# A change to a kernel

A Trainium2 kernel in Tile. Each change is traced through the code before it is run; then its result is given, and at the end why.

## The inputs

From the reference program:

~~~python
D_MODEL = 1024
BATCH = 1
SEQ = 1024
DEPTH = 2
D_MIX = D_MODEL
N_MIXERS = 4
D_GROUP = D_MIX // N_MIXERS
MLA_HEADS = 4
MLA_Q_RANK = D_MODEL // 4
MLA_KV_RANK = D_MODEL // 8
MLA_NOPE = 64
MLA_ROPE = 32
MLA_V = D_GROUP // MLA_HEADS
ROPE_THETA = 10000.0
CONV_WIDTH = 3
CONV_CH = D_GROUP
POOL_WINDOWS = (2, 4, 8, 16)
POOL_GROUPS = len(POOL_WINDOWS)
POOL_CH = D_GROUP // POOL_GROUPS
SWA_HEADS = 4
SWA_KV_HEADS = 2
SWA_HEAD_DIM = D_GROUP // SWA_HEADS
SWA_WINDOW = 128
BLOCK = 128
D_FF = -(-8 * D_MODEL // (3 * 256)) * 256
RMS_EPS = 1e-6
IN_SPLITS = (MLA_Q_RANK, MLA_KV_RANK, MLA_ROPE,
             CONV_CH, CONV_CH, CONV_CH,
             D_GROUP,
             SWA_HEADS * SWA_HEAD_DIM,
             SWA_KV_HEADS * SWA_HEAD_DIM,
             SWA_KV_HEADS * SWA_HEAD_DIM)
D_IN = sum(IN_SPLITS)
kernel_name = "hybrid_parallel_mla_conv_pool_swa"
_drawn_inputs = setup_inputs
def setup_inputs(seed: int = 0) -> dict:
    key = jax.random.key(seed)
    ks = jax.random.split(key, 17)
    f32 = jnp.float32
    def dense(k, shape, fan_in):
        return jax.random.normal(k, shape, f32) * fan_in ** -0.5
    def gain(k, shape):
        return 1.0 + 0.05 * jax.random.normal(k, shape, f32)
    return {
        "x": jax.random.normal(ks[0], (BATCH, SEQ, D_MODEL), f32),
        "attn_norm": gain(ks[1], (DEPTH, D_MODEL)),
        "w_in": dense(ks[2], (DEPTH, D_MODEL, D_IN), D_MODEL),
        "mla_q_norm": gain(ks[3], (DEPTH, MLA_Q_RANK)),
        "w_uq": dense(ks[4], (DEPTH, MLA_Q_RANK, MLA_HEADS * (MLA_NOPE + MLA_ROPE)), MLA_Q_RANK),
        "mla_kv_norm": gain(ks[5], (DEPTH, MLA_KV_RANK)),
        "w_ukv": dense(ks[6], (DEPTH, MLA_KV_RANK, MLA_HEADS * (MLA_NOPE + MLA_V)), MLA_KV_RANK),
        "conv_w": dense(ks[7], (DEPTH, CONV_WIDTH, CONV_CH), CONV_WIDTH),
        "pool_w": dense(ks[8], (DEPTH, POOL_GROUPS, POOL_CH, POOL_CH), POOL_CH),
        "pool_scale": gain(ks[9], (DEPTH, D_GROUP)),
        "swa_sinks": 0.5 * jax.random.normal(ks[10], (DEPTH, SWA_HEADS), f32),
        "mix_norm": gain(ks[11], (DEPTH, D_MIX)),
        "w_o": dense(ks[12], (DEPTH, D_MIX, D_MODEL), D_MIX),
        "ffn_norm": gain(ks[13], (DEPTH, D_MODEL)),
        "w_gate_up": dense(ks[14], (DEPTH, D_MODEL, 2 * D_FF), D_MODEL),
        "w_down": dense(ks[15], (DEPTH, D_FF, D_MODEL), D_FF),
        "final_norm": gain(ks[16], (D_MODEL,)),
    }
def setup_inputs(seed=0):
    import zlib
    import numpy as np
    out = dict(_drawn_inputs(seed))
    spreads = {}
    factors = {'mla_q_norm': 2.682}
    for name, (base, spread) in spreads.items():
        noise = np.random.default_rng([zlib.crc32(name.encode()), seed]).standard_normal(out[name].shape)
        drawn = base * np.exp(spread * noise) if base else spread * noise
        out[name] = __import__('jax').numpy.asarray(drawn.astype(out[name].dtype))
    for name, factor in factors.items():
        out[name] = (out[name] * factor).astype(out[name].dtype)
    return out
~~~

## The kernel

This version passes the check below. Parts that the changes do not touch are left out, as marked.

~~~python
import math
from collections import deque
from contextlib import ExitStack
import numpy as np
import concourse.bass as bass
import concourse.tile as tile
from concourse import mybir
from concourse._compat import with_exitstack
F32 = mybir.dt.float32
F32R = mybir.dt.float32r
AF = mybir.ActivationFunctionType
ALU = mybir.AluOpType
AX = mybir.AxisListType
P = 128
D = 1024
S = 1024
L = 2
HT = 512
NK = D // P
DFF = 2816
NFF = DFF // P
HEADS = 4
EPS = 1e-6
NEG = -1e30
POOL_W = (2, 4, 8, 16)
B11, B21, B22, N1, N2, T3, T4, B12 = range(8)
HALVES = (1, 0)
OUT_PARTS = tuple((d, t) for d in range(NK) for t in HALVES)
N_U = 47
NSP = 3
NG = NFF // 2
NPL = 3
PC_ATTN, PC_FFN, PC_MIX, PC_QN, PC_KVN, PC_CONV, PC_PS, PC_SINK = 0, 8, 16, 24, 26, 27, 33, 35
PC_N = 39
CC_ID, CC_E, CC_TRI, CC_SWA, CC_FIX, CC_INVW = 0, 128, 256, 768, 1792, 1824
CC_N = 1826
class Slots:
    def __init__(self, pool, n):
        self.pool = pool
        self.places = deque(range(n))
        self.halves = {F32: deque(), F32R: deque()}
        self.cur = [None] * n
        self.dt = [None] * n
    def pair(self, dt):
        i = self.places.popleft()
        self.cur[i] = self.pool.tile([P, 2, HT], dt, name=f"u{i}", tag=f"u{i}", bufs=1)
        self.dt[i] = dt
        return 2 * i
    def half(self, dt):
        h = self.halves[dt]
        if h:
            return h.popleft()
        i = self.pair(dt)
        h.append(i + 1)
        return i
    def free(self, i):
        h = self.halves[self.dt[i // 2]]
        if i ^ 1 in h:
            h.remove(i ^ 1)
            self.places.append(i // 2)
        else:
            h.append(i)
    def free_pair(self, i):
        self.places.append(i // 2)
class View:
    def __init__(self, slots, dt):
        self.s, self.dt = slots, dt
        self.free, self.free_pair = slots.free, slots.free_pair
    def half(self):
        return self.s.half(self.dt)
    def pair(self):
        return self.s.pair(self.dt)
    def ap(self, i):
        assert self.s.dt[i // 2] == self.dt
        return self.s.cur[i // 2][:, i % 2, :]
    def ap2(self, i):
        assert self.s.dt[i // 2] == self.dt and i % 2 == 0
        return self.s.cur[i // 2].rearrange("p a b -> p (a b)")
@with_exitstack
def trunk_kernel(ctx: ExitStack, tc: tile.TileContext, ins, out):
    nc = tc.nc
    act, dve, pe, pool, sp = nc.scalar, nc.vector, nc.tensor, nc.gpsimd, nc.sync
    cpool = ctx.enter_context(tc.tile_pool(name="const", bufs=1))
    wpool = ctx.enter_context(tc.tile_pool(name="w", bufs=2))
    tpool = ctx.enter_context(tc.tile_pool(name="tmp", bufs=6))
    spool = ctx.enter_context(tc.tile_pool(name="small", bufs=16))
    psum = ctx.enter_context(tc.tile_pool(name="ps", bufs=1, space=bass.MemoryType.PSUM))
    dpool = ctx.enter_context(tc.tile_pool(name="dram", bufs=1, space=bass.MemoryType.DRAM))
    slots = Slots(ctx.enter_context(tc.tile_pool(name="slots", bufs=1)), N_U)
    R, F = View(slots, F32R), View(slots, F32)
    def rd(ap):
        return ap.bitcast(F32)
    par = cpool.tile([P, L * PC_N + NK], F32, name="par")
    pool.dma_start(par, ins["params"])
    cst = cpool.tile([P, CC_N], F32, name="cst")
    ident = cst[:, CC_ID : CC_ID + P]
    ones = cpool.tile([P, P], F32, name="ones")
    dve.memset(ones, 1.0)
    ones_r = cpool.tile([P, P], F32R, name="ones_r")
    dve.tensor_copy(ones_r, ones)
    e_r = cpool.tile([P, P], F32R, name="e_r")
    nsink = cpool.tile([P, L * 4], F32, name="nsink")
    nffn = cpool.tile([P, L * NK], F32, name="nffn")
    act.preload_act_table_set("natural_log_exp_and_others")
    xs = dpool.tile([NK, P, S], F32, name="xs")
    xp = dpool.tile([NSP, P, S], F32, name="xp")
    xr = dpool.tile([NK, P, S], F32, name="xr")
    ad = [dpool.tile([P, NG * HT], F32, name=f"ad{n}") for n in range(7)]
    qd = dpool.tile([4, P, NK // 2 * NG * P], F32, name="qd")
    def dn_sums(l):
        n = HT // 2
        for c in range(0, NK // 2 * NG * P, n):
# ... lines 113 to 117 left out
            b11, b12, b21, b22 = (v[:, k] for k in range(4))
            for k, (o, u) in enumerate(((b22, b21), (b21, b11), (b11, b22), (b12, b11))):
                pool.tensor_tensor(out=o, in0=o, in1=u, op=ALU.add)
                if k % 2:
                    yield
            sp.dma_start(qd[:, :, cols].rearrange("b p n -> p b n"), v)
            F.free_pair(i)
    PS_BUFS = {"mm": 2, "s": 3, "t": 2, "pv": 1}
# ... lines 126 to 133 left out
    def ps(tag):
        if tag in turns:
            turns[tag].rotate(-1)
            tag = turns[tag][-1]
        return psum.tile([P, HT], F32, name=f"ps_{tag}", tag=tag, bufs=PS_BUFS[tag])
    def tmp(tag="te"):
        return tpool.tile([P, HT], F32, name=tag, tag=tag, bufs={"te": 2, "tn": 3, "tp": 3}[tag])
    def small(n):
        return spool.tile([P, n], F32, name=f"sm{n}", tag=f"sm{n}", bufs=16 if n < 16 else 2)
    ring = deque()
    def ring_next():
        if len(ring) == 2:
            ring_drop()
        ring.append((R.pair(), R.pair()))
        return ring[-1]
    def ring_drop():
        for i in ring.popleft():
            R.free_pair(i)
    def weights(src, n):
        if n > 2 * P:
            s = F.pair()
            raw = F.ap2(s)
            sp.dma_start(raw[:, :n], src)
            hi, lo = (R.ap2(i) for i in ring_next())
            F.free_pair(s)
        else:
            raw = wpool.tile([P, 2 * P], F32, name="vraw", tag="vraw")
            sp.dma_start(raw[:, :n], src)
            hi = wpool.tile([P, 2 * P], F32R, name="vhi", tag="vhi")
            lo = wpool.tile([P, 2 * P], F32R, name="vlo", tag="vlo")
        act.copy(hi[:, :n], raw[:, :n])
        dve.tensor_tensor(out=lo[:, :n], in0=raw[:, :n], in1=rd(hi[:, :n]), op=ALU.subtract)
        return hi, lo
    def rope_weights(l):
        s = F.half()
        raw = F.ap(s)
        sp.dma_start(raw, ins["w_kr"][l])
        w = R.ap2(ring_next()[0])
        F.free(s)
        rv = raw.rearrange("p (k c) -> p k c", k=NK)
        wv = w.rearrange("p (k h c) -> p k h c", k=NK, h=2)
        act.copy(wv[:, :, 0], rv)
        dve.tensor_tensor(out=wv[:, :, 1], in0=rv, in1=rd(wv[:, :, 0]), op=ALU.subtract)
        return w
    stream, fetched = deque(), deque()
    def expect(f, *args):
        stream.append((f, args))
    def expect_layer(l):
        for m in (2, 3, 0, 4, 5, 6, 1, 13, 14, 10, 11, 12, None, 7, 8, 9):
            if m is None:
                expect(rope_weights, l)
            else:
                expect(weights, ins["w_in"][l, m], 2 * HT)
        for d in range(NK):
            expect(weights, ins["w_o"][l, d, :, 2 * P :], 6 * P)
    def ahead():
        if stream and not fetched:
            f, args = stream.popleft()
            fetched.append(f(*args))
    def take():
        ahead()
        return fetched.popleft()
    def weights_slots(src, m, n):
        s = F.pair()
        raw = F.ap2(s)
        sp.dma_start(raw[:, : m * n].rearrange("p (m n) -> p m n", m=m), src)
        h, l = R.pair(), R.pair()
        F.free_pair(s)
        hi, lo = R.ap2(h)[:, : m * n], R.ap2(l)[:, : m * n]
        act.copy(hi, raw[:, : m * n])
        dve.tensor_tensor(out=lo, in0=raw[:, : m * n], in1=rd(hi), op=ALU.subtract)
        return h, l
    def mm3(o, terms, start=True, stop=True, again=False):
        n = len(terms)
        for k, (wh, wl, rh, rl) in enumerate(terms):
            for i, (w, r) in enumerate(((wh, rh), (wh, rl), (wl, rh))):
                pe.matmul(
                    o,
                    w,
                    r,
                    start=start and k == 0 and i == 0,
                    stop=stop and k == n - 1 and i == 2,
                    skip_group_check=again,
                )
    def split(hi, lo, f, gain=None):
        if gain is None:
            act.copy(hi, f)
            dve.tensor_tensor(out=lo, in0=f, in1=rd(hi), op=ALU.subtract)
        else:
            act.activation(hi, f, AF.Copy, scale=gain)
            dve.scalar_tensor_tensor(
                out=lo, in0=f, scalar=gain, in1=rd(hi), op0=ALU.mult, op1=ALU.subtract
            )
    def half_split(f, gain=None):
        h, l = R.half(), R.half()
        split(R.ap(h), R.ap(l), f, gain)
        return h, l
    whole = slice(0, HT)
    class SumSq:
        def __init__(self, n):
            self.n = n
            self.acc = [None, None]
            self.done = {}
            self.hl = {}
        def add(self, t, f, cols=whole):
            e = EPS * self.n / P
            m = self.done[t, cols.start] = self.done.get((t, cols.start), 0) + 1
            if self.acc[t] is None:
                self.acc[t] = F.half()
            a = F.ap(self.acc[t])[:, cols]
            if m == 1:
                act.activation(a, f, AF.Square)
                if self.n == P:
                    dve.tensor_scalar(out=a, in0=a, scalar1=e, scalar2=None, op0=ALU.add)
                return
            q = tmp("tn")[:, cols]
            act.activation(q, f, AF.Square)
            if m == self.n // P:
                dve.scalar_tensor_tensor(
                    out=a, in0=q, scalar=e, in1=a, op0=ALU.add, op1=ALU.add
                )
            else:
                dve.tensor_tensor(out=a, in0=a, in1=q, op=ALU.add)
        def parts(self, t, eng=pool):
            a, (h, lo) = F.ap(self.acc[t]), (R.half(), R.half())
            self.hl[t] = h, lo
            act.copy(R.ap(h), a)
            eng.tensor_tensor(out=R.ap(lo), in0=a, in1=rd(R.ap(h)), op=ALU.subtract)
        def rnorm(self, t, cols=whole, tag="t"):
            a, n = F.ap(self.acc[t])[:, cols], self.n
            p = ps(tag)[:, cols]
            if t in self.hl:
                for i, s in enumerate(self.hl[t]):
                    pe.matmul(p, ones_r, R.ap(s), start=i == 0, stop=i == 1)
                    R.free(s)
            else:
                pe.matmul(p, ones, a, start=True, stop=True)
            r0, q = tmp("tn")[:, cols], tmp("tn")[:, cols]
            act.activation(r0, p, AF.Ln, scale=1.0 / n)
            act.activation(r0, r0, AF.Exp, scale=-0.5)
            act.activation(q, r0, AF.Square)
            dve.scalar_tensor_tensor(
                out=q, in0=p, scalar=-0.5 / n, in1=q, op0=ALU.mult, op1=ALU.mult
            )
            dve.scalar_tensor_tensor(out=a, in0=q, scalar=1.5, in1=r0, op0=ALU.add, op1=ALU.mult)
            return self.acc[t]
    def mul_to(o, a, b):
        dve.tensor_tensor(out=o, in0=a, in1=b, op=ALU.mult)
    def pcol(l, c, rows=slice(0, P)):
        return par[rows, l * PC_N + c : l * PC_N + c + 1]
    hd = slice(0, 64)
    tl = slice(64, 128)
    x_in = ins["xT"]
    ss = SumSq(D)
    hh = [[None, None] for _ in range(NK)]
    xf = [[None, None] for _ in range(NK)]
    ratt = [None, None]
    def enter(t):
        for k in range(NK):
            s = xf[k][t] = F.half()
            sp.dma_start(F.ap(s), x_in[k, :, t * HT : (t + 1) * HT])
            hh[k][t] = half_split(F.ap(s), pcol(0, PC_ATTN + k))
    def enter_norm(t):
        for k in range(NK):
            ss.add(t, F.ap(xf[k][t]))
            F.free(xf[k][t])
        ratt[t] = ss.rnorm(t)
    def finish(x, t, cols):
        for d in range(NK):
            a = F.ap(x[d][t])[:, cols]
            g = par[:, L * PC_N + d : L * PC_N + d + 1]
            dve.scalar_tensor_tensor(
                out=a, in0=a, scalar=g, in1=F.ap(ratt[t])[:, cols], op0=ALU.mult, op1=ALU.mult
            )
            o = out[d, :, t * HT : (t + 1) * HT]
            sp.dma_start(o[:, cols], a)
    last_silu = None
    for l in range(L):
# ... lines 312 to 329 left out
        def project():
            w = take()
            pp = [proj(w, t) for t in range(2)]
            ahead()
            return pp
        def r_of(t):
            return F.ap(ratt[t])
        y = {}
        def ytiles(g):
            y[g] = [[F.half() for _ in range(2)] for _ in range(2)]
# ... lines 340 to 411 left out
        def swa_unit(g, i):
# ... lines 413 to 492 left out
            if i % 2:
                pyv = py.rearrange("p (i h q) -> p i h q", i=2, h=2)
                tt = tmp("tn")
                for h, rows in ((0, hd), (1, tl)):
                    tv = tt[rows, 0:256].rearrange("p (i q) -> p i q", i=2)
                    o = F.ap(y["d"][g][t])[rows, (b - 1) * P : (b + 1) * P]
                    act.copy(tv, pyv[tl, :, h, :])
                    dve.tensor_tensor(
                        out=o.rearrange("p (i q) -> p i q", i=2),
# ... lines 502 to 506 left out
        def swa_some(n):
            for _ in range(n):
                if units and qs[2 * units[0][0]][1] is not None:
                    g, i = units.popleft()
                    swa_unit(g, i)
                    if i == NK - 1:
                        for h in range(2):
                            for t in range(2):
                                R.free(qs[2 * g + h][t])
                        for n2 in range(2):
                            R.free_pair(kk[g][n2])
                            R.free(vs[g][n2])
        group_sq = {}
        def group_sums(g):
            sg = group_sq[g] = SumSq(2 * P)
            for t in range(2):
                for c in range(2):
                    sg.add(t, F.ap(y[g][c][t]))
                sg.parts(t)
        def group_scale(g):
            sg = group_sq[g]
            for t in range(2):
                r = sg.rnorm(t)
                for c in range(2):
                    a = F.ap(y[g][c][t])
                    mul_to(a, a, F.ap(r))
                F.free(r)
        mixed = {}
        def group_split(g, t):
            for c in range(2):
                s = y[g][c][t]
                order = "abcd".index(g)
                mixed[g, c, t] = half_split(F.ap(s), pcol(l, PC_MIX + 2 * order + c))
                F.free(s)
        y["b"] = [None, None]
        def conv(ct):
            z = F.pair()
            pp = project()
            for t in range(2):
                mul_to(F.ap(z + t), pp[t], r_of(t))
            yield
            pp = project()
            for t in range(2):
                f = tmp()
                mul_to(f, pp[t], r_of(t))
                mul_to(F.ap(z + t), F.ap(z + t), f)
            ac = F.pair()
            zf, af = F.ap2(z), F.ap2(ac)
            c = PC_CONV + ct
            act.activation(af, zf, AF.Copy, scale=pcol(l, c + 4))
            for lag, tap in ((1, c + 2), (2, c)):
                dve.scalar_tensor_tensor(
                    out=af[:, lag:],
                    in0=zf[:, : S - lag],
                    scalar=pcol(l, tap),
                    in1=af[:, lag:],
                    op0=ALU.mult,
                    op1=ALU.add,
                )
            F.free_pair(z)
            yield
            pp = project()
            for t in range(2):
                f = tmp()
                mul_to(f, pp[t], r_of(t))
                mul_to(F.ap(ac + t), F.ap(ac + t), f)
            y["b"][ct] = [ac, ac + 1]
            yield
# ... lines 575 to 579 left out
        raw = wpool.tile([P, 2 * P], F32, name="vraw", tag="vraw")
# ... lines 581 to 584 left out
        for ct in range(2):
# ... lines 586 to 591 left out
            def lagged(o, i, lag, rows=slice(0, P)):
                dve.tensor_copy(o[rows, :lag], i[rows, :lag])
                dve.tensor_tensor(
                    out=o[rows, lag:], in0=i[rows, lag:], in1=i[rows, : S - lag], op=ALU.add
                )
# ... lines 597 to 617 left out
            mul_to(sm, src[:, :16], cst[:, cf : cf + 16])
            dve.tensor_tensor(out=dst[:, :16], in0=sm, in1=uf[:, :16], op=ALU.subtract)
            F.free_pair(u)
            F.free_pair(b)
            for t in range(2):
                h, lo = half_split(dst[:, t * HT : (t + 1) * HT])
                p = ps("t")
                cs = slice(ct * P, (ct + 1) * P)
                mm3(p, [(wp[0][:, cs], wp[1][:, cs], R.ap(h), R.ap(lo))])
                act.activation(F.ap(y["c"][ct][t]), p, AF.Copy, scale=pcol(l, PC_PS + ct))
                R.free(h)
                R.free(lo)
            F.free_pair(a)
            swa_some(2)
        R.free(sw)
        rope = []
        for name in ("rope_k", "rope_q"):
            for t in range(2):
                rope.append(F.half())
                sp.dma_start(F.ap(rope[-1]), ins[name][:, t * HT : (t + 1) * HT])
        cq = [[None, None], [None, None]]
        sq_q = SumSq(2 * P)
        for m in range(2):
            pp = project() if m else nextp
            for t in range(2):
                f = tmp()
                mul_to(f, pp[t], r_of(t))
                cq[m][t] = half_split(f, pcol(l, PC_QN + m))
                sq_q.add(t, f)
            swa_some(2)
        for t in range(2):
            sq_q.parts(t)
        group_sums("c")
        ckv = [None, None]
        sq_kv = SumSq(P)
        pp = project()
        group_scale("c")
        for t in range(2):
            s = F.half()
            mul_to(F.ap(s), pp[t], r_of(t))
            sq_kv.add(t, F.ap(s))
            r = sq_kv.rnorm(t)
            mul_to(F.ap(s), F.ap(s), F.ap(r))
            F.free(r)
            ckv[t] = half_split(F.ap(s), pcol(l, PC_KVN))
            F.free(s)
        for t in HALVES:
            group_split("c", t)
        wkr = take()
        kb_ = [[[None, None], [None, None]] for _ in range(2)]
        for t in range(2):
            p = ps("mm")
            for k in range(NK):
                for n in range(2):
                    pe.matmul(
                        p,
                        wkr[:, k * P : (k + 1) * P],
                        R.ap(hh[k][t][n]),
                        start=k == 0 and n == 0,
                        stop=k == NK - 1 and n == 1,
                    )
            if t == 1:
                ahead()
            tk = rope[t]
            mul_to(F.ap(tk), F.ap(tk), r_of(t))
            f = tmp()
            mul_to(f, p, F.ap(tk))
            F.free(tk)
            kr = half_split(f)
            p = ps("t")
            for n in range(2):
                pe.matmul(p, e_r, R.ap(kr[n]), start=n == 0, stop=n == 1)
                R.free(kr[n])
            for s in range(2):
                kb_[s][0][t], kb_[s][1][t] = R.half(), R.half()
                split(R.ap(kb_[s][0][t])[tl], R.ap(kb_[s][1][t])[tl], p[tl])
        tq = []
        for t in range(2):
            s = rope[2 + t]
            r = sq_q.rnorm(t)
            mul_to(F.ap(s), F.ap(s), F.ap(r))
            F.free(r)
            tq.append(s)
        va = [None] * 4
        def values():
            wv = weights(ins["w_ukv"][l, :, 2 * P :], 2 * P)
            for jj in range(4):
                va[jj] = [R.half(), R.half()]
                t = jj // 2
                p = ps("mm")
                for b in range(2):
                    j = (jj % 2) * 2 + b
                    js = slice(j * P, (j + 1) * P)
                    mm3(
                        p[:, b * 256 : (b + 1) * 256],
                        [
                            (
                                R.ap(ckv[t][0])[:, js],
                                R.ap(ckv[t][1])[:, js],
                                wv[0][:, : 2 * P],
                                wv[1][:, : 2 * P],
                            )
                        ],
                    )
                pv = p.rearrange("p (b h d) -> p b h d", b=2, h=4)
                for hp in range(2):
                    o = R.ap(va[jj][hp]).rearrange("p (b h c d) -> p b h c d", b=2, h=2, c=2)
                    act.copy(o[:, :, :, 0, :], pv[:, :, 2 * hp : 2 * hp + 2, :])
                    dve.tensor_tensor(
                        out=o[:, :, :, 1, :],
                        in0=pv[:, :, 2 * hp : 2 * hp + 2, :],
                        in1=rd(o[:, :, :, 0, :]),
                        op=ALU.subtract,
                    )
        def v_of(j, h):
            o = R.ap(va[j // 2][h // 2])
            c = (j % 2) * 256 + (h % 2) * P
            return o[:, c : c + P]
        y["a"] = [[None, None], [None, None]]
        def keys(hp):
            w = weights(ins["w_ukv"][l, :, hp * P : (hp + 1) * P], P)
            for t in range(2):
                p = ps("s")
                mm3(p, [(w[0][:, :P], w[1][:, :P], R.ap(ckv[t][0]), R.ap(ckv[t][1]))])
                for s, own in ((0, hd), (1, tl)):
                    split(R.ap(kb_[s][0][t])[hd], R.ap(kb_[s][1][t])[hd], p[own])
        def queries(h, t):
            w = weights(ins["w_uq"][l, :, h * 2 * P : (h + 1) * 2 * P], 2 * P)
            p = ps("s" if h == 0 else "mm")
            mm3(
                p,
                [
                    (
                        w[0][:, m * P : (m + 1) * P],
                        w[1][:, m * P : (m + 1) * P],
                        R.ap(cq[m][t][0]),
                        R.ap(cq[m][t][1]),
                    )
                    for m in range(2)
                ],
            )
            f = tmp()
            mul_to(f, p, F.ap(tq[t]))
            return half_split(f)
# ... lines 762 to 829 left out
        def mix_values(h, t, pr, own):
            py = ps("pv")
            nj = 4 * t + 4
            for j in range(nj):
                b0 = max(j - 4 * t, 0)
                c0 = b0 * P
                p = ps("t")
                for b in range(b0, 4):
                    pe.transpose(
                        p[:, b * P : (b + 1) * P],
                        pr[b][j // 4][:, (j % 4) * P : (j % 4 + 1) * P],
                        ident,
                    )
                th, tlo = R.half(), R.half()
                split(R.ap(th)[:, c0:], R.ap(tlo)[:, c0:], p[:, c0:])
                if b0 == 3:
                    for s in (th, tlo):
                        pool.memset(rd(R.ap(s)[:, 256:384]), 0.0)
                    c0 = 256
                for n, s in enumerate((th, tlo)):
                    pe.matmul(
                        py[:, c0:],
                        v_of(j, h),
                        R.ap(s)[:, c0:],
                        start=j == 0 and n == 0,
                        stop=j == nj - 1 and n == 1,
                    )
                R.free(th)
                R.free(tlo)
            for s in own:
                F.free(s)
            if y["a"][h // 2][t] is None:
                y["a"][h // 2][t] = F.half()
            rows = hd if h % 2 == 0 else tl
            tt = tmp("tn")
            act.copy(tt[rows], py[tl])
            dve.tensor_tensor(
                out=F.ap(y["a"][h // 2][t])[rows], in0=py[hd], in1=tt[rows], op=ALU.add
            )
        x = [[None, None] for _ in range(NK)]
        def out_part(d, t):
# ... lines 871 to 882 left out
            mm3(p, terms)
            if t == HALVES[1]:
                ahead()
            dve.tensor_tensor(out=F.ap(s), in0=F.ap(s), in1=p, op=ALU.add)
            if d < NSP:
                sp.dma_start(xp[d][:, t * HT : (t + 1) * HT], F.ap(s))
                F.free(s)
            else:
                x[d][t] = s
        parts = deque(OUT_PARTS)
        coming = deque(OUT_PARTS)
        residual, out_w = [], []
        def fetch_x():
            if coming:
                d, t = coming.popleft()
                s = F.half()
                src = x_in[d] if l == 0 else xs[d]
                sp.dma_start(F.ap(s), src[:, t * HT : (t + 1) * HT])
                residual.append(s)
        def out_some(n):
            for _ in range(n):
                d, t = parts.popleft()
                out_part(d, t)
                if d == NK - 1:
                    for g in "dcb":
                        for c in range(2):
                            for s in mixed.pop((g, c, t)):
                                R.free(s)
        sg = SumSq(2 * P)
        def sums_a(t):
            for c in range(2):
                sg.add(t, F.ap(y["a"][c][t]))
            sg.parts(t)
        def norm_a(t):
            r = sg.rnorm(t)
            ma = []
            for c in range(2):
                a = F.ap(y["a"][c][t])
                mul_to(a, a, F.ap(r))
                ma.append(half_split(a, pcol(l, PC_MIX + c)))
                F.free(y["a"][c][t])
            F.free(r)
            return ma
        hb = [[None] * (NK // 2) for _ in range(8)]
        ss2 = SumSq(D)
        def minus(o, a, b):
            dve.scalar_tensor_tensor(
                out=o, in0=a, scalar=-1.0, in1=b, op0=ALU.mult, op1=ALU.subtract
            )
        def combine(j):
            (a0, b0), (a1, b1) = [[F.ap(x[2 * j + n][t]) for t in HALVES] for n in range(2)]
            c = PC_FFN + 2 * j
            g0, g1, n = pcol(l, c), pcol(l, c + 1), l * NK + 2 * j + 1
            v0, v1 = tmp("te"), tmp("te")
            act.activation(v0, b0, AF.Copy, scale=g0)
            act.activation(v1, b1, AF.Copy, scale=g1)
            n1, n2, t3, t4 = tmp("tp"), tmp("tp"), tmp("tp"), tmp("tp")
            dve.scalar_tensor_tensor(
                out=n1, in0=a0, scalar=g0, in1=v0, op0=ALU.mult, op1=ALU.subtract
            )
            minus(n2, n1, v1)
            hb[N2][j] = half_split(n2)
            hb[N1][j] = half_split(n1)
            dve.tensor_tensor(out=t3, in0=v1, in1=v0, op=ALU.subtract)
            hb[T3][j] = half_split(t3)
            dve.scalar_tensor_tensor(
                out=t4,
                in0=a1,
                scalar=nffn[:, n : n + 1],
                in1=n2,
                op0=ALU.mult,
                op1=ALU.subtract,
            )
            hb[T4][j] = half_split(t4)
            for n in range(2):
                for u in range(2):
                    F.free(x[2 * j + n][u])
        def out_last(t, ma):
            for d in range(NSP):
                x[d][t] = F.half()
                sp.dma_start(F.ap(x[d][t]), xp[d][:, t * HT : (t + 1) * HT])
            for d in range(NK):
                p = ps("wide")
                wh, wl = (R.ap2(i) for i in wa[d // 4])
                terms = []
                for c in range(2):
                    o = (d % 4) * 2 * P + c * P
                    ks = slice(o, o + P)
                    terms.append((wh[:, ks], wl[:, ks], R.ap(ma[c][0]), R.ap(ma[c][1])))
                mm3(p, terms)
                a = F.ap(x[d][t])
                dve.tensor_tensor(out=a, in0=a, in1=p, op=ALU.add)
                c = ((B11, B21), (B12, B22))[HALVES.index(t)][d % 2]
                hb[c][d // 2] = half_split(a, pcol(l, PC_FFN + d))
                sp.dma_start(xr[d][:, t * HT : (t + 1) * HT], a)
                ss2.add(t, a)
            for hl in ma:
                for s in hl:
                    R.free(s)
        def gu_load(f):
            raw = F.pair(), F.pair()
            for n in range(2):
                sp.dma_start(F.ap2(raw[n]), ins["w_gu"][l, f, n])
            return raw
        def pair_split(s):
            h, lo = R.pair(), R.pair()
            split(R.ap2(h), R.ap2(lo), F.ap2(s))
            return h, lo
        class GateUp:
            def __init__(self, f):
                self.raw = F.pair(), F.pair()
                for n in range(2):
                    sp.dma_start(F.ap2(self.raw[n]), ins["w_gu"][l, f, n])
            def sums(self):
                w1, w2 = self.raw
                q = self.q = F.pair()
                a11, a22, a21 = F.ap(w1), F.ap(w1 + 1), F.ap(w2 + 1)
                pool.tensor_tensor(out=F.ap(q + 1), in0=a21, in1=a22, op=ALU.add)
                pool.tensor_tensor(out=F.ap(q), in0=a21, in1=a11, op=ALU.add)
                pool.tensor_tensor(out=a21, in0=F.ap(q + 1), in1=a11, op=ALU.add)
            def split_plain(self):
                self.s1, self.s2 = pair_split(self.raw[0]), pair_split(self.raw[1])
                for i in self.raw:
                    F.free_pair(i)
            def split1(self):
                self.s1 = pair_split(self.raw[0])
            def split2(self):
                F.free_pair(self.raw[0])
                self.s2 = pair_split(self.raw[1])
            def split3(self):
                self.sq = pair_split(self.q)
                F.free_pair(self.q)
            def sum4(self):
                q4 = F.ap(self.raw[1])
                pool.tensor_tensor(out=q4, in0=q4, in1=F.ap(self.raw[1] + 1), op=ALU.add)
            def split4(self):
                self.s4 = half_split(F.ap(self.raw[1]))
                F.free_pair(self.raw[1])
        def product(p, w, b, start=True, stop=True, again=False):
            terms = []
            for j, hl in enumerate(b):
                ks = slice(j * P, (j + 1) * P)
                terms.append((w[0][:, ks], w[1][:, ks], R.ap(hl[0]), R.ap(hl[1])))
            mm3(p, terms, start, stop, again)
        def onto(p, w, b):
            product(p, w, b, False, True, True)
        def blocks(hl, n):
            return tuple(R.ap(i + n) for i in hl)
        def snap(p):
            o = tmp("tn")
            act.copy(o, p)
            return o
        def gu_start(w, between=None):
            w.pa, pd = ps("aa"), ps("ad")
            product(w.pa, blocks(w.s1, 0), hb[B11])
            k1 = snap(w.pa)
            if between:
                between()
            product(pd, blocks(w.s2, 0), hb[B21])
            w.gate = tmp("tp")
            dve.tensor_tensor(out=w.gate, in0=pd, in1=k1, op=ALU.add)
        steps = ((0, 0), (0, 1), (1, 0), (1, 1), (2, 0), (2, 1), (3, 1), (3, 0))
        pieces = (0, 3, 2, 2, 1, 1, 2, 2)
        conv1 = conv(1)
        group_sums("d")
        next(conv1)
        group_scale("d")
        keys(0)
        group_split("d", 1)
        prev = None
        qn = queries(*steps[0])
        for n, (h, t) in enumerate(steps):
            if n == 4:
                keys(1)
# ... lines 1057 to 1062 left out
            if n == 0:
                group_split("d", 0)
                next(conv1)
                for k in range(NK):
                    for u in range(2):
                        for s in hh[k][u]:
                            R.free(s)
                for u in range(2):
                    F.free(ratt[u])
                group_sums("b")
                qn = queries(*steps[1])
                values()
                group_scale("b")
                group_split("b", 1)
                group_split("b", 0)
                fetch_x()
                fetch_x()
            if prev:
                mix_values(*prev)
            prev = (h, t, *pr)
            out_some(pieces[n])
            if n == 6:
                for sl in cq + [ckv]:
                    for u in range(2):
                        for s in sl[u]:
# ... lines 1088 to 1093 left out
                for jj in range(4):
                    R.free(va[jj][0])
                wa = []
                for k in range(2):
                    src = ins["w_o"][l, 4 * k : 4 * k + 4, :, : 2 * P]
                    wa.append(weights_slots(src.rearrange("d p n -> p d n"), 4, 2 * P))
        for n in range(2):
            R.free(kb_[1][n][1])
            R.free(va[2 + n][1])
        sums_a(1)
        mix_values(*prev)
        ma1 = norm_a(1)
        for n in range(2):
            R.free(kb_[1][n][0])
            R.free(va[n][1])
        sums_a(0)
        out_some(len(parts))
        ma0 = norm_a(0)
        out_last(HALVES[0], ma1)
        while ring:
            ring_drop()
        std = [GateUp(f) for f in range(2)]
        std[0].split_plain()
        out_last(HALVES[1], ma0)
        for pair in wa:
            for i in pair:
                R.free_pair(i)
        std[1].split_plain()
        acts = {f: [] for f in range(NPL)}
        def plain(f, u):
            w, b = std[f], ((B11, B21), (B12, B22))[u]
            pg, pu = ps("wide"), ps("wide")
            product(pg, blocks(w.s1, 0), hb[b[0]], True, False)
            product(pg, blocks(w.s2, 0), hb[b[1]], False, True)
            product(pu, blocks(w.s2, 1), hb[b[0]], True, False)
            product(pu, blocks(w.s1, 1), hb[b[1]], False, True)
            waiting.append((f, u, pg, pu))
            if u:
                for i in w.s1 + w.s2:
                    R.free_pair(i)
        pending = None
        r2, waiting, raw_gates, gates = [], [], [], []
        def plain_gates():
            for f, u, pg, pu in waiting:
                gate = tmp("tp")
                mul_to(gate, pg, r2[u])
                raw_gates.append((f, u, gate, pu))
            waiting.clear()
        def plain_silus():
            for f, u, gate, pu in raw_gates:
                silu(gate, r2[u])
                gates.append((f, u, gate, pu))
            raw_gates.clear()
        def plain_acts():
            for f, u, gate, pu in gates:
                acts[f].append(F.half())
                mul_to(F.ap(acts[f][u]), pu, gate)
            gates.clear()
        def neg_mul(o, a, b):
            dve.scalar_tensor_tensor(
                out=o, in0=a, scalar=-1.0, in1=b, op0=ALU.mult, op1=ALU.mult
            )
        def silu(g, r):
            nonlocal last_silu
            last_silu = act.activation(g, g, AF.Silu)
            pool.tensor_tensor(out=g, in0=g, in1=r, op=ALU.mult)
# ... lines 1160 to 1173 left out
        def second(f, gate, up):
            silu(gate, r2[1])
            acts[f].append(F.half())
            neg_mul(F.ap(acts[f][1]), up, gate)
        def used(*cs):
            for c in cs:
                for hl in hb[c]:
                    for i in hl:
                        R.free(i)
        def ad_of(c, g):
            return ad[c][:, g * HT : (g + 1) * HT]
        NM = NK // 2
        KW = NG * P
        order = (B11, B21, N1, N2, T3, T4, B22)
        class Wide:
            def __init__(self, v):
                self.v, self.i = v, (v.pair(), v.half())
            def parts(self):
                return self.v.ap2(self.i[0]), self.v.ap(self.i[1])[:, : KW - 2 * HT]
            def col(self, j):
                p, h = self.parts()
                return p[:, j * P : (j + 1) * P] if j < NK else h[:, (j - NK) * P :][:, :P]
            def free(self):
                self.v.free_pair(self.i[0])
                self.v.free(self.i[1])
        def dn_raw(c, m):
            w = Wide(F)
            q = {N1: 3, N2: 0, T3: 2, B22: 1}
            src = qd[q[c]] if c in q else ins["w_dn"][l, {B11: 0, B21: 1, T4: 3}[c]]
            for o, a, b in zip(w.parts(), (0, 2 * HT), (2 * HT, KW)):
                sp.dma_start(o, src[:, m * KW + a : m * KW + b])
            return w
        def dn_weights(raw):
            h, lo = Wide(R), Wide(R)
            for o, q, f in zip(h.parts(), lo.parts(), raw.parts()):
                split(o, q, f)
            raw.free()
            return h, lo
        def dn_acts(c, n):
            return dn_acts_split(*dn_acts_raw(c, n))
        def dn_acts_raw(c, n):
            if 2 * n + 1 < NG:
                s = F.pair()
                sp.dma_start(F.ap2(s), ad[c][:, 2 * n * HT : (2 * n + 2) * HT])
                return s, True
            s = F.half()
            sp.dma_start(F.ap(s), ad_of(c, 2 * n))
            return s, False
        def dn_acts_split(s, both):
            if both:
                h, lo = R.pair(), R.pair()
                split(R.ap2(h), R.ap2(lo), F.ap2(s))
                F.free_pair(s)
                return [(h, lo), (h + 1, lo + 1)]
            hl = half_split(F.ap(s))
            F.free(s)
            return [hl]
        NA = (NG + 1) // 2
        units = [(c, m) for c in order for m in range(NM)]
# ... lines 1233 to 1235 left out
        def dn_start(n):
            if n < 2:
                raws.append(dn_raw(*units[n]))
            first.append([dn_acts_raw(order[0], 2 * n + i) for i in range(2)])
            if n == 1:
                wq.append(dn_weights(raws.popleft()))
            if n > 0:
                for r in first.popleft():
                    cur.extend(dn_acts_split(*r))
        def norm(u):
            r2.append(F.ap(ss2.rnorm(HALVES[u], tag="pv")))
        std.append(GateUp(2))
        plain(0, 0)
        combine(0)
        ss2.parts(HALVES[0])
        plain(1, 0)
        norm(0)
        combine(1)
        plain_gates()
        ss2.parts(HALVES[1])
        plain(0, 1)
        norm(1)
        plain_silus()
        plain_gates()
        combine(2)
        plain_acts()
        std[2].split_plain()
        w = GateUp(3)
        plain(1, 1)
# ... lines 1265 to 1278 left out
        plain_gates()
        for hl in hb[B12]:
            for i in hl:
                R.free(i)
        w.split3()
# ... lines 1284 to 1363 left out
        if pl is not None:
            tc.add_manual_dep(
# ... lines 1366 to 1371 left out
        ss = SumSq(D)
# ... lines 1373 to 1375 left out
        def done(d, t):
            a = F.ap(x[d][t])
            if not last:
                hh[d][t] = half_split(a, pcol(l + 1, PC_ATTN + d))
                sp.dma_start(xs[d][:, t * HT : (t + 1) * HT], a)
            for cols in [whole] if not last or t == 0 else [slice(0, 256), slice(256, HT)]:
                ss.add(t, a[:, cols], cols)
            if not last:
                F.free(x[d][t])
        def evac(c, m, p, cols=whole):
            d, t, op = {
                B11: (2 * m, 0, ALU.add),
                B21: (2 * m, 0, ALU.add),
                N1: (2 * m + 1, 1, ALU.subtract),
                N2: (2 * m, 1, ALU.add),
                T3: (2 * m + 1, 1, ALU.subtract),
                T4: (2 * m + 1, 0, ALU.subtract),
                B22: (2 * m, 1, ALU.add),
            }[c]
            a = F.ap(x[d][t])[:, cols]
            dve.tensor_tensor(out=a, in0=a, in1=p[:, cols], op=op)
        def accumulate(p, w, c, j, cols=whole):
            first = c in (B11, B21, N1)
            hl = [R.ap(i)[:, cols] for i in cur[j]]
            mm3(p[:, cols], [(w[0].col(j), w[1].col(j), *hl)], j == 0 and first, j == NG - 1, not first)
# ... lines 1401 to 1406 left out
        for n, (c, m) in enumerate(units):
# ... lines 1408 to 1424 left out
            elif c in (B21, N1):
                banks["c", m] = ps("dc")
            p = banks["c" if c in (B21, N1, B22) else "a", m]
            if last and c == B22:
                tail.append((m, p, w))
# ... lines 1430 to 1445 left out
            elif c == T4:
                done(2 * m + 1, 0)
                done(2 * m + 1, 1)
            elif c == B22:
                done(2 * m, 1)
                if m == 0:
                    expect_layer(l + 1)
                    ahead()
                if m == 1:
                    ss.parts(0)
                if m == 2:
                    ratt[0] = ss.rnorm(0, tag="pv")
                if m == NM - 1:
                    ratt[1] = ss.rnorm(1, tag="pv")
        for cols in (slice(0, 256), slice(256, HT)) if last else ():
            for m, p, w in tail:
                for j in range(NG):
                    accumulate(p, w, B22, j, cols)
                if cols.start == 0 and m == 0:
                    ratt[0] = ss.rnorm(0, tag="pv")
                    finish(x, 0, whole)
                evac(B22, m, p, cols)
                ss.add(1, F.ap(x[2 * m][1])[:, cols], cols)
            ratt[1] = ss.rnorm(1, cols, tag="s")
            finish(x, 1, cols)
def _constants():
# ... lines 1472 to 1474 left out
    cos, sin = np.cos(ang).astype(f).T, np.sin(ang).astype(f).T
    cc, ss = np.concatenate([cos, cos]), np.concatenate([-sin, sin])
    sc = f(1.0 / math.sqrt(96.0))
    rope_q = np.concatenate([np.full((64, S), sc, f), cc * sc, ss * sc]).astype(f)
    rope_k = np.concatenate([cc, ss, cc, ss]).astype(f)
    c = np.zeros((P, CC_N), f)
    p = np.arange(P)
# ... lines 1482 to 1499 left out
    def tiles(w):
        l, k, n = w.shape
        return w.reshape(l, k // P, P, n // P, P).transpose(0, 3, 2, 1, 4)
    def cols(v):
        return v.reshape(L, -1, P).transpose(2, 0, 1)
# ... lines 1505 to 1509 left out
    cq, ckv, kr, gb, gc, u, pl, q, k, v = (w[:, :, o[n] : o[n + 1]] for n in range(10))
# ... lines 1511 to 1564 left out
def kernel(**inputs):
    import concourse.bacc as _bacc
    import concourse.tile as _tile
    from concourse import mybir as _mybir
    from concourse.bass_utils import run_bass_kernel_spmd as _run
    arrays = _layout({k: np.asarray(v) for k, v in inputs.items()})
    nc = _bacc.Bacc("TRN2", target_bir_lowering=False, num_devices=1, dynamic_dma_scratch_size=2048)
    feeds, ins = {}, {}
    for name, a in arrays.items():
        feeds[f"in_{name}"] = a
        ins[name] = nc.dram_tensor(
            f"in_{name}", a.shape, _mybir.dt.from_np(a.dtype), kind="ExternalInput"
        ).ap()
    o = nc.dram_tensor("out_0", (NK, P, S), F32, kind="ExternalOutput").ap()
    with _tile.TileContext(nc) as tc:
        trunk_kernel(tc, ins, o)
    r = _run(nc, [feeds], core_ids=[0])
    got = np.asarray(r.results[0]["out_0"]).reshape(D, S)
    return np.ascontiguousarray(got.T).reshape(1, S, D)
~~~

## The check

Each version is built for the chip and then run in the instruction-level simulator with its race detector on. The run must end, and the outputs must be finite and agree with the reference within bounds. A version can fail by a data race, a semaphore race, a deadlock, NaN or inf, wrong values, a read of memory that it has not written, or a refusal by the build. The simulator fills memory that was never written with NaN and refuses most reads of bytes that still belong to an earlier tile. Tile gives a tile its slot at its first write; tiles of one tag take their slots in the order in which the code first writes them, while other ready work may be reordered; a deadlock over slots is found when the kernel is built.

## Change 1, to the kernel above

~~~diff
--- before.py
+++ after.py
@@ -96,8 +96,6 @@
     ident = cst[:, CC_ID : CC_ID + P]
     ones = cpool.tile([P, P], F32, name="ones")
     dve.memset(ones, 1.0)
-    ones_r = cpool.tile([P, P], F32R, name="ones_r")
-    dve.tensor_copy(ones_r, ones)
     e_r = cpool.tile([P, P], F32R, name="e_r")
     nsink = cpool.tile([P, L * 4], F32, name="nsink")
     nffn = cpool.tile([P, L * NK], F32, name="nffn")
@@ -234,7 +232,6 @@
             self.n = n
             self.acc = [None, None]
             self.done = {}
-            self.hl = {}
         def add(self, t, f, cols=whole):
             e = EPS * self.n / P
             m = self.done[t, cols.start] = self.done.get((t, cols.start), 0) + 1
@@ -254,20 +251,10 @@
                 )
             else:
                 dve.tensor_tensor(out=a, in0=a, in1=q, op=ALU.add)
-        def parts(self, t, eng=pool):
-            a, (h, lo) = F.ap(self.acc[t]), (R.half(), R.half())
-            self.hl[t] = h, lo
-            act.copy(R.ap(h), a)
-            eng.tensor_tensor(out=R.ap(lo), in0=a, in1=rd(R.ap(h)), op=ALU.subtract)
         def rnorm(self, t, cols=whole, tag="t"):
             a, n = F.ap(self.acc[t])[:, cols], self.n
             p = ps(tag)[:, cols]
-            if t in self.hl:
-                for i, s in enumerate(self.hl[t]):
-                    pe.matmul(p, ones_r, R.ap(s), start=i == 0, stop=i == 1)
-                    R.free(s)
-            else:
-                pe.matmul(p, ones, a, start=True, stop=True)
+            pe.matmul(p, ones, a, start=True, stop=True)
             r0, q = tmp("tn")[:, cols], tmp("tn")[:, cols]
             act.activation(r0, p, AF.Ln, scale=1.0 / n)
             act.activation(r0, r0, AF.Exp, scale=-0.5)
@@ -516,16 +503,11 @@
                         for n2 in range(2):
                             R.free_pair(kk[g][n2])
                             R.free(vs[g][n2])
-        group_sq = {}
-        def group_sums(g):
-            sg = group_sq[g] = SumSq(2 * P)
+        def group_scale(g):
+            sg = SumSq(2 * P)
             for t in range(2):
                 for c in range(2):
                     sg.add(t, F.ap(y[g][c][t]))
-                sg.parts(t)
-        def group_scale(g):
-            sg = group_sq[g]
-            for t in range(2):
                 r = sg.rnorm(t)
                 for c in range(2):
                     a = F.ap(y[g][c][t])
@@ -645,13 +627,10 @@
                 cq[m][t] = half_split(f, pcol(l, PC_QN + m))
                 sq_q.add(t, f)
             swa_some(2)
-        for t in range(2):
-            sq_q.parts(t)
-        group_sums("c")
+        group_scale("c")
         ckv = [None, None]
         sq_kv = SumSq(P)
         pp = project()
-        group_scale("c")
         for t in range(2):
             s = F.half()
             mul_to(F.ap(s), pp[t], r_of(t))
@@ -909,11 +888,9 @@
                             for s in mixed.pop((g, c, t)):
                                 R.free(s)
         sg = SumSq(2 * P)
-        def sums_a(t):
+        def norm_a(t):
             for c in range(2):
                 sg.add(t, F.ap(y["a"][c][t]))
-            sg.parts(t)
-        def norm_a(t):
             r = sg.rnorm(t)
             ma = []
             for c in range(2):
@@ -1044,7 +1021,6 @@
         steps = ((0, 0), (0, 1), (1, 0), (1, 1), (2, 0), (2, 1), (3, 1), (3, 0))
         pieces = (0, 3, 2, 2, 1, 1, 2, 2)
         conv1 = conv(1)
-        group_sums("d")
         next(conv1)
         group_scale("d")
         keys(0)
@@ -1069,7 +1045,6 @@
                             R.free(s)
                 for u in range(2):
                     F.free(ratt[u])
-                group_sums("b")
                 qn = queries(*steps[1])
                 values()
                 group_scale("b")
@@ -1100,15 +1075,13 @@
         for n in range(2):
             R.free(kb_[1][n][1])
             R.free(va[2 + n][1])
-        sums_a(1)
+        ma1 = norm_a(1)
         mix_values(*prev)
-        ma1 = norm_a(1)
         for n in range(2):
             R.free(kb_[1][n][0])
             R.free(va[n][1])
-        sums_a(0)
+        ma0 = norm_a(0)
         out_some(len(parts))
-        ma0 = norm_a(0)
         out_last(HALVES[0], ma1)
         while ring:
             ring_drop()
@@ -1247,12 +1220,10 @@
         std.append(GateUp(2))
         plain(0, 0)
         combine(0)
-        ss2.parts(HALVES[0])
         plain(1, 0)
         norm(0)
         combine(1)
         plain_gates()
-        ss2.parts(HALVES[1])
         plain(0, 1)
         norm(1)
         plain_silus()
@@ -1452,8 +1423,6 @@
                     expect_layer(l + 1)
                     ahead()
                 if m == 1:
-                    ss.parts(0)
-                if m == 2:
                     ratt[0] = ss.rnorm(0, tag="pv")
                 if m == NM - 1:
                     ratt[1] = ss.rnorm(1, tag="pv")
@@ -1576,7 +1545,7 @@
             f"in_{name}", a.shape, _mybir.dt.from_np(a.dtype), kind="ExternalInput"
         ).ap()
     o = nc.dram_tensor("out_0", (NK, P, S), F32, kind="ExternalOutput").ap()
-    with _tile.TileContext(nc) as tc:
+    with _tile.TileContext(nc, schedule_with_timeline_sim=True) as tc:
         trunk_kernel(tc, ins, o)
     r = _run(nc, [feeds], core_ids=[0])
     got = np.asarray(r.results[0]["out_0"]).reshape(D, S)
~~~

### Trace

1. Hunks in order.
(a) `ones_r` and its copy are removed from `cpool`.
(b) `self.hl` is removed.
(c) `parts` is removed. `rnorm` always issues `pe.matmul(p, ones, a, start=True, stop=True)` into the `ps(tag)` bank.
(d) `group_sums` and `group_sq` are folded into `group_scale`, touching `y[g]`, tag `tn` and bank `t`.
(e) The query `parts` calls go, and `group_scale("c")` moves ahead of `project()`.
(f) `sums_a` is folded into `norm_a`.
(g) `group_sums("d")` and `group_sums("b")` are removed.
(h) `norm_a(1)` moves before the last `mix_values`, and `norm_a(0)` before `out_some(len(parts))`.
(i) Both `ss2.parts` calls are removed.
(j) The down-projection `rnorm(0)` moves from `m == 2` to `m == 1`.
(k) `TileContext` gets `schedule_with_timeline_sim=True`.

2. Removed names. Does any printed line still read `ones_r`, `hl` of a `SumSq`, `parts(`, `group_sums`, `group_sq` or `sums_a`? The printed `ones_r` reader was in `rnorm` and is replaced. The `parts` calls for `sq_q`, `sg`, `ss2` and `ss` are all deleted. Other uses of `hl` are local names, and `Wide.parts` and the deque `parts` are different objects. A use in left-out lines cannot be seen. On the printed lines this closes.

3. Is the new matmul legal and of the right value? `ones` is F32 [128,128], written by `dve.memset(ones, 1.0)`. `a` is an F32 [128,512] half in SBUF, and `p` is F32 [128,512], which is 2048 bytes, exactly one bank. The Trainium skill's PSUM page limits one matmul output to a bank and says the first matmul of a group clears the accumulate bits. `start=True, stop=True` makes a group of one matmul, which relies on no old bits. Numerically, the old hi plus lo product summed the same `a` against ones; the new one takes `a` directly in F32. `sq_kv` and `enter_norm` used this branch, and each column sum over 128 partitions has the same meaning. Closed as to value.

4. Is each `acc` fully written before its `rnorm`? For n = 256, `add` with m = 1 writes `a` by Square. With m = 2 = n // P it takes `q` from `tn` and adds e and `q`. The matmul follows. For n = 1024, m runs from 1 to 8 and only the eighth adds e. For n = 128, m = 1 adds e at once. The last `dve.scalar_tensor_tensor(out=a, ...)` overwrites `a` after the matmul read it; it takes `q`, which was computed from `p`, so it follows that matmul through data. Tile also tracks the write after read. Closed.

5. `group_scale("c")` early. By hand: t = 0 takes one F half for acc, two adds, bank `t`, three `tn` tiles, two in-place products, and `F.free(r)`; t = 1 repeats. `y["c"][ct][t]` was written by the `act.activation(F.ap(y["c"][ct][t]), p, ...)` of both `ct` trips earlier. `project()` afterwards reads none of it. `tn` has three buffers: the add's `q` is last read by the add on `a`, then `r0` and `q` are taken, and the next t's `q` waits only for readers already traced. No cycle arises.

6. `sq_q` now has no `parts`. Its acc is held until `r = sq_q.rnorm(t)`, as before, with four fewer R halves held. `F.free(r)` follows `mul_to(F.ap(s), F.ap(s), F.ap(r))`. Closed.

7. Groups "d" and "b". Is "d" complete at `group_scale("d")`? The old `group_sums("d")` stood before `next(conv1)` and read the same `y["d"]`, and the printed conv steps write only `z`, `ac` and `y["b"]`. For "b", `y["b"][ct] = [ac, ac + 1]` is set in conv's last part. The old sums came after the same `next(conv1)`, and the new read is later, after `values()`, which touches only `va` and `ckv`. Neither early read nor early free appears.

8. `norm_a(1)` before `mix_values(*prev)`. The steps end with (3,1), (3,0). In trip n = 7, `mix_values(*prev)` runs with (3,1), then `prev` becomes (3,0). So before the move point heads 0 to 3 of t = 1 have all written `y["a"][0][1]` and `y["a"][1][1]`. The remaining call writes `y["a"][1][0]` only. `norm_a(1)` frees t = 1 halves, which (3,0) never names. `norm_a(0)` still follows that call, so both row ranges of t = 0 are written. Closed.

9. Could the moves exhaust the 47 slot pairs, so that `popleft` fails? The old peak in the last `mix_values`: acc 1 F, parts 2 R, `y["a"]` for t = 1 2 F, and `th`/`tlo` 2 R, seven halves beside `own`. New: four R in `ma1` plus two R, six. Inside `norm_a(1)` the peak is acc, one remaining y and four R, again six. The lines just above freed `kb_[1][n][1]` and `va[2 + n][1]`, four R halves in all. At `out_some` the old holding was 4 R of `ma1`, 2 R, 1 F and 2 F, nine; the new is 8 R. Pairing of halves may cost a place, and the exact stock depends on left-out lines, so a small doubt stays.

10. Does moving `rnorm(0, tag="pv")` to `m == 1` read an unfinished sum? `order` puts T4 before B22, and `done(2 * m + 1, 0)` is under T4 for all m. `done(2*m, 0)` is in left-out lines, but the removed `ss.parts(0)` at `m == 1` copied the same acc, so a sum incomplete there would already have been short.

11. Is `pv` possibly held by a live accumulator at `m == 1`? B22 uses `banks["c", m]`, with m = 2 and 3 still open from N1. The `turns` table is left out. In the last layer's tail, `ratt[0] = ss.rnorm(0, tag="pv")` at m = 0 runs before any `evac(B22, ...)`, with all four "c" banks open. A "c" bank on `pv`, which has one buffer, would there wait on a later evacuation. That argues `pv` is outside the "c" set, and the "a" banks feed T4, which `order` puts wholly before B22. Closed as far as printed lines allow.

12. `ss2`: `norm(0)` after `plain(1, 0)` reads acc for t = 1, filled by eight adds in `out_last(HALVES[0], ma1)`. `norm(1)` reads the one from `out_last(HALVES[1], ma0)`. Both share bank `pv`, whose first reader chain ends before the second write. `r2[u]` still appears before `plain_gates` reads it. Closed.

13. The scheduler flag. It alters the order in which ready work is placed, and semaphores are still generated from tracked dependencies. The Trainium skill does not say what the flag does. The printed `tc.add_manual_dep` adds edges whose ends are partly left out, so a build cycle cannot be wholly excluded, though nothing printed shows one.

14. Weighing. No certain fault was found. The riskiest new access is `norm_a(1)` reading and freeing `y["a"][c][1]` before the final `mix_values`; `steps` ending in `(3, 1), (3, 0)` closes it. Remaining doubts are slot or scheduling deadlock, then slot exhaustion. The forecast is that the version passes.

Verdict before the run: it passes the check (chance of passing: 80 in 100).

### Result

The version passed the check.

## Why change 1 passed

A near version produced NaN or inf:

~~~text
NonfiniteError: dt.float32@ps_t_1706_set:[[512, 128], [1, 512]]_acted has 128 nonfinite elements, 0.1953125%
~~~

From that version to this one (the hunks that bear on the fault; 16 others are left out):

~~~diff
--- before.py
+++ after.py
@@ -517,22 +504,13 @@
                             R.free_pair(kk[g][n2])
                             R.free(vs[g][n2])
-        group_sq = {}
-        def group_sums(g):
-            sg = group_sq[g] = SumSq(2 * P)
+        def group_scale(g):
+            sg = SumSq(2 * P)
             for t in range(2):
-                s = sg.acc[t] = F.half()
-                q, (a, b) = F.half(), (F.ap(y[g][c][t]) for c in range(2))
-                pool.tensor_tensor(out=F.ap(s), in0=a, in1=a, op=ALU.mult)
-                pool.tensor_tensor(out=F.ap(q), in0=b, in1=b, op=ALU.mult)
-                pool.tensor_tensor(out=F.ap(s), in0=F.ap(s), in1=F.ap(q), op=ALU.add)
-                F.free(q)
-                sg.parts(t)
-        def group_scale(g):
-            sg = group_sq[g]
-            for t in range(2):
+                for c in range(2):
+                    sg.add(t, F.ap(y[g][c][t]))
                 r = sg.rnorm(t)
                 for c in range(2):
                     a = F.ap(y[g][c][t])
-                    pool.tensor_tensor(out=a, in0=a, in1=F.ap(r), op=ALU.mult)
+                    mul_to(a, a, F.ap(r))
                 F.free(r)
         mixed = {}
~~~

The place that could most easily break is the Ln in `rnorm`, `act.activation(r0, p, AF.Ln, scale=1.0 / n)`, which needs a positive sum. After the change `group_scale` itself gathers its squares through `sg.add`, as `group_sums` did before it, and the second call (m = 2 = n // P) runs `in0=q, scalar=e, in1=a`. With n = 256, e = 1e-6 * 256 / 128 = 2e-6, so 128 partitions add 2.56e-4 and p / n is at least 1e-6.

The near version's `group_sums` squared and added on `pool` and never added e. Its message counts 128 nonfinite elements of [128, 512]: 128 / 65536 is 0.1953125%. A ones matmul gives every partition the same column sum, so this fits one zero column and Ln(0). Likely it is token 0 of group "c", where `in0=sm, in1=uf[:, :16], op=ALU.subtract` takes a one-token mean minus that token; the correction constants and the mean's lines are left out. The message names `ps_t`, not the group.

The rule, from the printed lines, is that epsilon exists only inside `SumSq.add`. Both kernels on either side of change 1 call `sg.add`, which protects them. The other moves pass because reads still follow complete writes: before the moved `norm_a(1)`, the step (3, 1) has already been mixed.

The trace in hindsight. The forecast was right. Step 4 decided it: it showed the call that adds e, without noting that a column can be exactly zero.

False words, step 7: conv "write only `z`, `ac` and `y["b"]`"; it also writes `f = tmp()` and project's PSUM. Step 7: `values()` "touches only `va` and `ckv`"; it also uses `wv` and `ps("mm")`. Step 8: "writes `y["a"][1][0]` only"; true among `y` tiles, but it also writes `th`, `tlo`, `py` and `tt`. None changes a result.

Steps 10 and 11 rested partly on left-out lines, and step 7 on a third `next(conv1)` not printed. The pass settles the slot doubt of step 9 and the scheduling doubt of step 13 for this build; a chip was not run.

To carry over. When a sum-of-squares routine is replaced or bypassed, check that the new path still adds epsilon before a Ln or reciprocal root, and look for columns that are exactly zero, such as the first token of a mean-minus-self pool.
